# Two-layer hybrid attention and recurrence step with squared-ReLU feed-forward

A Trainium2 kernel in Tile, and a series of changes to it. Each change is traced through the code, then its result is given.

The kernel runs two layers over 1056 tokens held in two halves of 512 and 544 columns: a mixer, an output projection with residual, and a feed-forward block. Matrix operands are split into a high and a low F32R part and multiplied in three matmuls that accumulate in PSUM; the up projection uses seven Winograd products, and `load_u` applies the rectified square to values read back from DRAM. Every elementwise operation and DMA is queued as an `Op` that takes its edges from `conflicts` over earlier accesses of the same tile, and `advance` issues it in modelled time, while a matmul is issued at its call once its operands have ended. `fresh` hands the accesses of the tile that leaves a ring to the tile that takes its place, so slot reuse is ordered by the same edges. `slack` changes only the priority among operations that are already ready.

## The inputs

The reference program's inputs, by name, type and shape:

~~~text
x_prompt: float32 [1, 1024, 1024]
x_sample: float32 [8, 4, 1024]
cache_k: float32 [2, 8, 128, 2, 64]
cache_v: float32 [2, 8, 128, 2, 64]
state_hgrn: float32 [2, 8, 4, 128, 128]
attn_norm: float32 [2, 1024]
w_in: float32 [2, 1024, 2816]
att_sinks: float32 [2, 8]
hgrn_lower_bounds: float32 [2, 512]
hgrn_out_norm: float32 [2, 128]
w_o: float32 [2, 1024, 1024]
mlp_norm: float32 [2, 1024]
w_up: float32 [2, 1024, 4096]
w_down: float32 [2, 4096, 1024]
final_norm: float32 [1024]
~~~

## The kernel

This version passes the check below. Parts that the changes do not touch are left out, as marked.

~~~python
import itertools
from contextlib import ExitStack
import concourse.bass as bass
import concourse.tile as tile
from concourse import mybir
from concourse._compat import with_exitstack
F32 = mybir.dt.float32
F32R = mybir.dt.float32r
U8 = mybir.dt.uint8
AF = mybir.ActivationFunctionType
ALU = mybir.AluOpType
AX = mybir.AxisListType
PSUM = bass.MemoryType.PSUM
P = 128
D = 1024
KD = D // P
NP = 1024
NS = 32
T = NP + NS
DEPTH = 2
NB = 8
DFF = 4096
IN_W = 2816
EPS = 1e-6
NEG = -1e30
HALF = [(0, 512), (512, 544)]
CHUNK = [[(0, 512)], [(0, 272), (272, 272)]]
LATENCY = 0.0
STEP = 0.1
SLACK = 6.0
TSW = 1.5
URGENT = 6.0
SUMS = 20.0
LP = 2
AB = 2
HB = 2
AS = 0.0
HS = 0.0
LO = 0
PER = 1
KEY_E = 'V'
PRD_E = 'G'
QRY_E = 'V'
RAW = 3
E = mybir.EngineType
ENGINES = {E.PE, E.Activation, E.DVE, E.Pool, E.SP}
NPRE = 4
RP = 4
TAIL = [(0, (0, 512)), (1, (0, 352)), (1, (352, 192))]
LEVELS = [1, 2, 4, 8, 16, 32, 64]
SWAP = [*range(8, 16), *range(8), *range(16, 32)]
FG = 4
WINO = [("A11", "B11"), ("S3", "T3"), ("S2", "T2"), ("A12", "B21"), ("S1", "T1"), ("S4", "B22"), ("A22", "T4")]
MORD = [0, 4, 1, 5, 2, 6, 3, 7]
NG = DFF // (P * FG)
UNIT = KD * P
ORDER = [[('f', 0), ('h', 0), ('i', 0), ('k', 0), ('v', 0), ('q', 0), ('f', 1), ('g', 0), ('h', 1), ('i', 1), ('q', 1), ('g', 1), ('q', 2), ('f', 2), ('h', 2), ('i', 2), ('q', 3), ('g', 2), ('f', 3), ('h', 3), ('i', 3), ('g', 3)], [('k', 0), ('v', 0), ('i', 0), ('q', 0), ('f', 0), ('h', 0), ('g', 0), ('q', 1), ('f', 1), ('h', 1), ('q', 2), ('i', 1), ('g', 1), ('f', 2), ('q', 3), ('h', 2), ('g', 2), ('i', 2), ('f', 3), ('h', 3), ('g', 3), ('i', 3)]]
# ... lines 58 to 63 left out
):
    nc = tc.nc
    TE = nc.tensor
    clock, slack, port = [0.0], [0.0], [0.0]
    state, rings, engines, count = {}, {}, [], itertools.count()
    def key(x):
        n = x.tensor.name
        return (n, x.offset) if n.startswith(("xd", "mixd", "ud")) else n
    def extent(x):
        if x.tensor.name.startswith(("xd", "mixd", "ud")):
            return 0, 1, 0, 1
        (step, n), rest = x.ap[0], x.ap[1:]
        lo, p = x.offset % step, x.offset // step
        return lo, lo + 1 + sum((c - 1) * d for d, c in rest), p, p + n
    def conflicts(x, write):
        a = state[key(x)] = [e for e in state.get(key(x), []) if e[1].end is None or e[1].end > clock[0]]
        lo, hi, p, q = extent(x)
        return [op for (l, h, r, t), op, w in a if (write or w) and l < hi and lo < h and r < q and p < t]
    def access(x, write, op):
        state.setdefault(key(x), []).append((extent(x), op, write))
    def ended(ops):
        return all(op.end is not None and op.end <= clock[0] for op in ops)
    def fresh(t, ring, bufs):
        r = rings.setdefault(ring, [])
        r.append(key(t[:, 0:1]))
        if len(r) > bufs:
            state[r[-1]] = [((0, 1 << 30, 0, P), op, False) for _, op, _ in state.get(r.pop(0), [])]
        return t
    def slot(ring, bufs, n=1):
        r = rings.get(ring, [])
        return all(ended(e[1] for e in state.get(k, [])) for k in r[:max(n - bufs + len(r), 0)])
    def there(x):
        return ended(op for _, op, w in state.get(key(x), []) if w)
    class Op:
        def __init__(self, eng, ins, outs, emit, cost, after=(), port=False):
            self.eng, self.emit, self.cost, self.end, self.port = eng, emit, cost, None, port
            self.prio, self.est, self.left, self.wake = clock[0] + slack[0], clock[0], 0, []
            self.seq = next(count)
            for op in {op for x in ins for op in conflicts(x, False)} | {
                    op for x in list(outs) + list(after) for op in conflicts(x, True)}:
                if op.end is None:
                    op.wake.append(self)
                    self.left += 1
                else:
                    self.est = max(self.est, op.end)
            for x in ins:
                access(x, False, self)
            for x in outs:
                access(x, True, self)
            if not self.left:
                eng.ready.append(self)
        def start(self, t):
            if self.port:
                t = max(t, port[0])
            self.eng.at, self.end = self.eng.take(t, self.cost())
            if self.port:
# ... lines 120 to 122 left out
            for op in self.wake:
                op.est = max(op.est, self.end)
                op.left -= 1
                if not op.left:
                    op.eng.ready.append(op)
    def advance(t):
        while True:
            first, eng = min(((max(e.at, min(op.est for op in e.ready)), i) for i, e in enumerate(engines) if e.ready),
                             default=(1e9, None))
            if first > t:
                return first
            eng = engines[eng]
            min((op for op in eng.ready if op.est <= first), key=lambda op: (op.prio + eng.extra(op), op.seq)).start(first)
    def drain(keys=None):
        while any(e.ready for e in engines) and (keys is None or any(
                op.end is None for k in keys for _, op, _ in state.get(k, []))):
            advance(advance(clock[0]))
    class Pool:
        def __init__(self, name, side="left"):
            self.guard = tc.tile_pool(name=name, bufs=1, reuse_waits="tile", side=side)
            self.pool, self.keys, self.used = self.guard.__enter__(), [], False
        def tile(self, *args, **kw):
            t = self.pool.tile(*args, **kw)
            self.keys.append(key(t[:, 0:1]))
            return t
        def busy(self):
            return not all(ended(e[1] for e in state.get(k, [])) for k in self.keys)
        def close(self):
            drain(self.keys)
            self.guard.__exit__(None, None, None)
    class Engine:
        def __init__(self, eng, cost, latency):
            self.eng, self.cost, self.at, self.ready, self.latency = eng, cost, 0.0, [], latency + LATENCY
            engines.append(self)
        def take(self, t, d):
            return t + d, t + d + self.latency
        def extra(self, op):
            return 0.0
        def __getattr__(self, op):
            f = getattr(self.eng, op)
            def call(*args, **kw):
                outs = [x for x in (kw["out"] if "out" in kw else args[0], kw.get("accum_out")) if x is not None]
                ins = [x for k, x in kw.items() if k not in ("out", "accum_out") and hasattr(x, "tensor")]
                shared = self is G or self is V and op not in ALONE and not any(
                    x.tensor.name.startswith(PSUM_TILES) for x in ins + outs)
                o = Op(self, ins, outs, lambda: f(*args, **kw), lambda: self.cost(op, outs[0], kw), port=shared)
                o.func = kw.get("func")
            return call
    class Scalar(Engine):
        table = None
        def extra(self, op):
            return TSW if op.func in TABLES and op.func != self.table else 0.0
    class Queue(Engine):
        def take(self, t, d):
            return t + d, t + d + 2.1
    def cols(x):
        n = 1
        for d in x.shape[1:]:
            n *= d
        return n
    TABLES = (AF.Exp, AF.Sigmoid, AF.Sqrt)
    ALONE = ("reciprocal", "tensor_reduce", "stream_shuffle", "memset")
    PSUM_TILES = ("acc", "sps", "tps", "aops", "ssps", "stps", "sops", "kvs", "dg", "lv", "ktp", "ktsp", "kv", "so",
                  "hops", "otp", "osp", "onp", "ksp", "vtp", "vsp", "hvp", "hvsp", "ssp")
    def act_cost(op, out, kw):
        t = 0.1 + 0.83e-3 * cols(out) + (0.18 if "accum_out" in kw else 0.0)
        if kw["func"] in TABLES and kw["func"] != S.table:
            S.table = kw["func"]
            t += 1.28
        return t
    V = Engine(nc.vector, lambda op, out, kw: 0.06 + cols(out if op != "tensor_reduce" else kw["in_"]) * (
        6.3e-3 if op == "reciprocal" else 0.7e-3 if op in ("tensor_scalar", "tensor_copy") else 1.05e-3), 0.13)
    S = Scalar(nc.scalar, act_cost, 0.14)
    G = Engine(nc.gpsimd, lambda op, out, kw: 0.05 + cols(out) * (2.3e-3 if op == "tensor_tensor" else 1.37e-3), 0.08)
    DQ = Queue(nc.sync, None, 0.0)
    EN = dict(V=V, S=S, G=G)
    PE_ = EN[PRD_E]
    KE, QE = EN[KEY_E], EN[QRY_E]
    def dma(out, in_, after=()):
        own = lambda x: [x] if not x.tensor.name.startswith("o_") else []
        Op(DQ, own(in_), own(out), lambda: nc.sync.dma_start(out=out, in_=in_),
           lambda: 0.05 + cols(out) * out.shape[0] * 4 / 3.6e5, after).func = None
    const = ctx.enter_context(tc.tile_pool(name="const", bufs=1))
    wpool = ctx.enter_context(tc.tile_pool(name="wpool", bufs=2))
    act = ctx.enter_context(tc.tile_pool(name="act", bufs=16))
    psA = ctx.enter_context(tc.tile_pool(name="psA", bufs=2, space=PSUM))
    psM = ctx.enter_context(tc.tile_pool(name="psM", bufs=4, space=PSUM))
    dram = ctx.enter_context(tc.tile_pool(name="dram", bufs=1, space=bass.MemoryType.DRAM))
    ctx.enter_context(tc.manual_schedule(engines=ENGINES))
    def mx(name, own=False):
        tag, bufs = (name, 1) if own else ("mx", 4)
        return fresh(psM.tile([P, 512], F32, tag=tag, name=name, bufs=bufs), tag, bufs)
    def load_const(src, shape, name, dt=F32):
        t = const.tile(list(shape), dt, name=name)
        dma(out=t, in_=src)
        return t
    eps_t = const.tile([P, 1], F32, name="eps_t")
    V.memset(eps_t, EPS)
    qbd = const.tile([P, 2, 4, 2, 4, 4], F32, name="qbd")
    G.memset(qbd, 0.0)
    carry = const.tile([P, 4, P], F32, name="carry")
    ones_r = const.tile([P, P], F32R, name="ones_r")
# ... lines 225 to 227 left out
    rstd = [const.tile([P, n], F32, name=f"rstd{h}") for h, (_, n) in enumerate(HALF)]
    lmask = const.tile([P, 7 * 128], U8, name="lmask")
    slmask = const.tile([NS, 2, 16], U8, name="slmask")
    xd = [xt] + [dram.tile([KD, P, T], F32, name=f"xd{l}") for l in range(1, DEPTH)]
    mixd = [dram.tile([KD, P, T], F32, name=f"mixd{l}") for l in range(DEPTH)]
    ud = [dram.tile([DFF // P, P, T], F32, name=f"ud{l}") for l in range(DEPTH)]
    class Done:
        def __init__(self, end):
            self.end = end
    def tensor(t, out, ins, first, emit):
        wait = [op for x in ins for op in conflicts(x, False)] + (conflicts(out, True) if first else [])
        wait = [op for op in wait if not isinstance(op, Done)]
        while any(op.end is None for op in wait):
            advance(advance(clock[0]))
        clock[0] = max([op.end for op in wait] + [clock[0]]) + t
        advance(clock[0])
        emit()
# ... lines 245 to 248 left out
    def mm(out, lhsT, rhs, **kw):
        n, m = cols(rhs), out.shape[0]
        t = max(256, n) * 4.25e-4 + 0.0094 if rhs.dtype == F32R else max(
            0.224 * m / P, n * {64: 1.04e-3, 32: 0.58e-3}.get(m, 1.75e-3))
        tensor(t, out, [lhsT, rhs], kw["start"], lambda: TE.matmul(out, lhsT, rhs, **kw))
    def tp(out, in_, idn):
        tensor(0.11, out, [in_], True, lambda: TE.transpose(out, in_, idn))
    class Lane:
        def __init__(self, gens=(), banks=1, slack=0.0):
            self.q, self.done, self.need, self.banks, self.slack = list(gens), 0, [], banks, slack
        def add(self, gen):
            self.q.append(gen)
        def ready(self):
            return self.q and all(there(x) for x in self.need if x is not None) and slot("mx", 4, self.banks)
# ... lines 263 to 273 left out
    def spawn(gen):
        tasks.append(Lane([gen]))
        return tasks[-1]
# ... lines 277 to 292 left out
    def view(t, offset, *dims):
        a = t[:, 0:1]
        return bass.AP(a.tensor, a.offset + offset, [list(a.ap[0])] + [list(d) for d in dims])
    def split(src, name, tag, pool, shape, scale=None):
        hi = fresh(pool.tile(shape, F32R, tag=tag, name=name + "h"), tag, 16)
        lo = fresh(pool.tile(shape, F32R, tag=tag, name=name + "l"), tag, 16)
        sc = 1.0 if scale is None else scale
        S.activation(out=hi, in_=src, func=AF.Identity, scale=sc)
        V.scalar_tensor_tensor(
            out=lo, in0=src, scalar=sc, in1=hi.bitcast(F32), op0=ALU.mult, op1=ALU.subtract)
        return hi, lo
    class Weights:
        def __init__(self):
            self.src, self.raw, self.until, self.units, self.index, self.parts = [], [], [], [], {}, []
            self.last, self.s2 = 1 << 30, None
        def add(self, key, src, kt):
            self.index[key] = len(self.units)
            self.until.append(len(self.units))
            self.units.append((2, kt, [len(self.src)]))
            self.src.append(src)
        def add_pair(self, key, *srcs):
            n = len(self.units)
            for i, (piece, *_) in enumerate(WINO):
                self.index[(*key, i)] = n + i
                self.units.append((1, piece, [len(self.src), len(self.src) + 1]))
            self.until += [n + 5, n + 6]
            self.src += srcs
        def load(self, cut=1, then=()):
            raw = fresh(wpool.tile([P, UNIT], F32, tag="wraw", name="wraw", bufs=RAW), "wraw", RAW)
# ... lines 322 to 327 left out
        def may_load(self):
            i = len(self.raw)
            return i < len(self.src) and (i < RAW or self.until[i - RAW] < len(self.parts))
        def split(self, eng):
# ... lines 332 to 334 left out
            tiles = lambda: [fresh(wpool.tile([P, 512], F32R, tag=t, name=t, bufs=6), t, 6) for t in ("whi", "wlo")]
            def two(hi, lo, x):
                S.activation(out=hi, in_=x, func=AF.Copy)
                eng.tensor_tensor(out=lo, in0=x, in1=hi.bitcast(F32), op=ALU.subtract)
            if isinstance(kind, str):
# ... lines 340 to 344 left out
                elif kind == "S2":
                    self.s2 = fresh(wpool.tile([P, 512], F32, tag="ws", name="ws", bufs=1), "ws", 1)
# ... lines 347 to 361 left out
        def split_last(self):
            n = UNIT // FG
            while len(self.parts) < len(self.units):
# ... lines 365 to 368 left out
                for o in range(0, UNIT, 512):
                    hi, lo = (fresh(act.tile([P, 512], F32R, tag="A0", name="wl"), "A0", 16) for _ in range(2))
# ... lines 371 to 374 left out
        def reach(self, j, eng=V):
            while len(self.parts) <= min(j, self.last - 1, len(self.units) - 1):
                while len(self.raw) <= self.units[len(self.parts)][2][-1]:
                    self.load()
                self.split(eng)
        def get(self, key, b=0, room=6, oldest=None):
            j = self.index[key]
            i, n = j if oldest is None else oldest, 0
            while i < len(self.units) and n + self.units[i][0] <= room:
                n += self.units[i][0]
                i += 1
            self.reach(i - 1)
            while self.may_load():
                self.load()
            return [tuple(t[:, b * P:(b + 1) * P] for t in p) for p in self.parts[j]]
    wide = [False]
    def bank(own=True):
        return fresh(psA.tile([P, 512], F32, tag="acc", name="acc"), "acc", 2) if own else mx("acc")
    def part(acc, w, x, k, o=0, n=512):
        for i, (a, b) in enumerate(((0, 0), (0, 1), (1, 0))):
            mm(acc[:, :n], w[k][a], x[k][b][:, o:o + n], start=(k == 0 and i == 0),
               stop=(k == len(w) - 1 and i == 2))
    def product(acc, w, x, o=0, n=512):
        for k in range(len(w)):
            part(acc, w, x, k, o, n)
            if k % PER == PER - 1 and k < len(w) - 1:
                yield
    def dense(w, x, chunk, evac, need=None, acc=None):
        o, n = chunk
        if acc is None:
            while not slot("acc", 2) and not (wide[0] and slot("mx", 4)):
                yield
            acc = bank(slot("acc", 2))
            yield from product(acc, w, x, o, n)
        while need is not None and not rstd_ok[need]:
            yield
        slack[0] = -URGENT
        evac(acc[:, :n], o, n)
        slack[0] = 0.0
        yield
    rstd_ok = [False, False]
    def reciprocal(x):
        n = x.shape[-1]
        for o in range(0, n, n // RP):
            V.reciprocal(out=x[:, o:o + n // RP], in_=x[:, o:o + n // RP])
    class Norm:
        def __init__(self, pool, h, chunks=None, ring=None, direct=0, share=False):
            self.h, self.chunks, self.direct, self.share = h, chunks or CHUNK[h], direct, share
            self.o, self.n = self.chunks[0][0], sum(n for _, n in self.chunks)
            self.ring = ring or (lambda name, bufs, dt=F32: fresh(
                pool.tile([P, 544], dt, tag=name, name=name, bufs=bufs), name, bufs))
            self.ss = []
            rstd_ok[h] = False
        def add(self, k, x):
            x = x[:, self.o:self.o + self.n]
            new = k < 2 or k >= KD + 1 - self.direct
            sq = (self.ring("ss", 2) if k < 2 else self.ring("tmp", 3))[:, :self.n]
            if self.share and k % 2:
                G.tensor_tensor(out=sq, in0=x, in1=x, op=ALU.mult)
            else:
                S.activation(out=sq, in_=x, func=AF.Square)
            if new:
                self.ss.append(sq)
            else:
                (V if k % 2 or self.share else G).tensor_tensor(out=self.ss[k % 2], in0=self.ss[k % 2], in1=sq, op=ALU.add)
        def finish(self):
            ss, h = self.ss, self.h
            if not self.direct:
                V.tensor_tensor(out=ss[1], in0=ss[0], in1=ss[1], op=ALU.add)
                hi, lo = (self.ring("tmp", 3, F32R)[:, :self.n] for _ in range(2))
                S.activation(out=hi, in_=ss[1], func=AF.Copy)
                V.tensor_tensor(out=lo, in0=ss[1], in1=hi.bitcast(F32), op=ALU.subtract)
                ss = [hi, lo]
            yield ss
            for o, n in self.chunks:
                ps = mx("ssp")
                for i, t in enumerate(ss):
                    mm(ps[:, :n], ones if self.direct else ones_r, t[:, o - self.o:o - self.o + n], start=(i == 0), stop=(i == len(ss) - 1))
                S.activation(out=rstd[h][:, o:o + n], in_=ps[:, :n], func=AF.Sqrt, scale=1.0 / D, bias=eps_t)
                reciprocal(rstd[h][:, o:o + n])
            rstd_ok[h] = True
    def make_xg(xt, g, h, k):
        return split(xt[k][h], f"xg{h}", f"A{h}", act, [P, HALF[h][1]], scale=g[:, k:k + 1])
    poolR = Pool("init", "right")
    W = Weights()
# ... lines 460 to 473 left out
    def x_tiles(pool):
        return [[pool.tile([P, n], F32, name=f"xT{k}_{h}", tag=f"xT{k}_{h}") for h, (_, n) in enumerate(HALF)]
                for k in range(KD)]
    poolR.used = True
    xT0 = x_tiles(poolR)
    def load_x(k, h):
        base, n = HALF[h]
        dma(out=xT0[k][h], in_=xt[k, :, base:base + n])
# ... lines 482 to 492 left out
    lm_t = poolR.tile([P, 7 * 128], F32, name="lm_t", tag="lm_t")
# ... lines 494 to 507 left out
    slm_t = poolR.tile([NS, 2, 16], F32, name="slm_t", tag="slm_t")
# ... lines 509 to 511 left out
    nsink = const.tile([P, DEPTH, 4, 2], F32, name="nsink")
    V.tensor_scalar(out=nsink, in0=sink_t, scalar1=-1.0, scalar2=None, op0=ALU.mult)
    nsrow = const.tile([P, DEPTH], F32, name="nsrow")
    V.tensor_scalar(out=nsrow, in0=srow_t, scalar1=-1.0, scalar2=None, op0=ALU.mult)
    lb = const.tile([P, DEPTH, 4], F32, name="lb")
    om = const.tile([P, DEPTH, 4], F32, name="om")
    pe = const.tile([P, DEPTH, 4], F32, name="pe")
    pmx = const.tile([P, 4], F32, name="pmx")
# ... lines 520 to 569 left out
    def wait(need, gen):
        yield need
        yield from gen
    def mixer(l, xg, pre, before):
        poolH, poolA = Pool(f"hg{l}"), None
        att0, hg0 = att.done, hg.done
        def tile_of(pool):
            def t(tag, bufs=1, shape=None, name=None, dt=F32):
                return fresh(pool().tile(shape or [P, 544], dt, tag=tag, name=name or tag, bufs=bufs), tag, bufs)
            return t
# ... lines 580 to 585 left out
        def split_mix(k, h, t):
            n = HALF[h][1]
            mixhl[h][k] = split(t[:, :n], f"mx{h}", f"A{h}", act, [P, n])
        samples = []
        def load_mix(k, h):
            base, n = HALF[h]
            t = tH("mixH", 2, name="mixL")
            dma(out=t[:, :n], in_=mixd[l][k, :, base:base + n], after=samples if h == 1 and k < 4 else ())
            split_mix(k, h, t)
        def spill_mix(k, h, t, n):
            base = HALF[h][0]
            dma(out=mixd[l][k, :, base:base + n], in_=t[:, :n])
        def stored(k, h):
            if free[h]:
                load_mix(k, h)
            else:
                spilled[h].append(k)
        def put_mix(k, h, t):
            if free[h]:
                split_mix(k, h, t)
            else:
                spill_mix(k, h, t, HALF[h][1])
                spilled[h].append(k)
        def set_free(h):
            free[h] = True
            for k in spilled[h]:
                load_mix(k, h)
# ... lines 613 to 923 left out
        for h in range(2):
# ... lines 925 to 938 left out
            def k_work(z, h=h):
# ... lines 940 to 952 left out
                if h == 1:
# ... lines 954 to 958 left out
                    tp(ps[:, 2 * P:3 * P], k[:, 384:512], ident)
                    S.activation(out=kts, in_=ps[:NS, P:2 * P], func=AF.Copy)
                    S.activation(out=ktp, in_=ps[:, 2 * P:3 * P], func=AF.Copy)
                    dma(out=nkp[l], in_=ktp)
                    new_cache(nks, ck, kts)
            def new_cache(dst, src, new):
                dma(out=dst[l, :, 0:124, :], in_=src[l, :, 4:128, :])
                for b in range(NB):
                    dma(out=dst[l, b, 124:128, :], in_=new[4 * b:4 * b + 4, :])
            def v_work(z, h=h):
                yield [z]
                vt = tA("vt", 2, [P, 4, P])
                ps = mx("vtp")
                for c in range(4):
                    tp(ps[:, c * P:(c + 1) * P], z[:, c * P:(c + 1) * P], ident)
                S.activation(out=vt, in_=ps.rearrange("p (c e) -> p c e", c=4), func=AF.Copy)
                kv[h] = vt
                if h == 1:
                    vs = tA("vs", 1, [NS, P])
                    ps = mx("vsp")
                    tp(ps[:NS, 0:P], z[:, 512:544], ident)
                    S.activation(out=vs, in_=ps[:NS, 0:P], func=AF.Copy)
                    kv["vs"] = vs
                    dma(out=nvp[l], in_=vt[:, 3, :])
                    new_cache(nvs, cv, vs)
            def hv_work(z, s, h=h):
# ... lines 985 to 987 left out
                for c in range(4):
                    tp(ps[:, c * P:(c + 1) * P], z[:, c * P:(c + 1) * P], ident)
                S.activation(out=hv, in_=ps.rearrange("p (c e) -> p c e", c=4), func=AF.Copy)
                if h == 1:
                    zrep = z[:, 0:P]
# ... lines 993 to 997 left out
                    tp(ps[:, 0:P], zrep, ident)
                    S.activation(out=hvs, in_=ps[:NS, 0:P], func=AF.Copy)
                    S.activation(out=vst, in_=ps[:, 0:P], func=AF.Copy)
                    V.tensor_tensor(out=vst[64:128], in0=ps[64:128, 0:P], in1=vst[64:128].bitcast(F32),
                                    op=ALU.subtract)
                    s["hvs"], s["vst"] = hvs, vst
                s["hv"] = hv
            heads, zuse = [{} for _ in range(4)], []
            for i, (kind, m) in enumerate(ORDER[h]):
# ... lines 1007 to 1014 left out
                if poolA is None and kind in "kvq":
                    while before.used or (l and before.busy()):
                        yield
                    before.close()
# ... lines 1019 to 1021 left out
                def ev(ps, o, w):
                    V.tensor_tensor(out=z[:, o:o + w], in0=ps, in1=rstd[h][:, o:o + w], op=ALU.mult)
                w = W.get((l, h, kind, m))
                for chunk in CHUNK[h]:
# ... lines 1026 to 1034 left out
                elif kind == "q":
# ... lines 1036 to 1039 left out
                    for j in range(2):
                        r, ro = slice(j * 64, j * 64 + 64), slice(64 - j * 64, 128 - j * 64)
                        S.activation(out=q[r, j, :], in_=qt[r, :512], func=AF.Copy)
                        V.tensor_tensor(out=q[ro, j, :], in0=qt[r, :512], in1=q[r, j, :].bitcast(F32),
                                        op=ALU.subtract)
                        if h == 1:
                            V.tensor_copy(
                                out=qbd[r, :, :, j, m, :].rearrange("p g b t -> p (g b) t"),
                                in_=qt[r, 512:544].rearrange("p (b t) -> p b t", t=4))
                    def chain(h=h, m=m, q=q):
                        while ("k", h) not in kv or h not in kv:
                            yield
                        yield [q, kst, kv[h]]
                        yield from attention(h, m, q)
                        if h == 1 and m == 3:
                            yield from sample_attention()
# ... lines 1056 to 1068 left out
                    def chain(h=h, m=m, s=s):
                        yield [s["q"], s["k"]]
                        yield from hgrn(h, m, s)
# ... lines 1072 to 1081 left out
        def finish_att():
            while att.done - att0 < 8:
                yield
            poolA.close()
        def finish_hg():
            while hg.done - hg0 < 8 or states[-1].q:
                yield
            poolH.close()
        def half1_done():
            while None in mixhl[0]:
                yield
        return finish_att, finish_hg, half1_done, mixhl
    def main():
        xg, pre, before = [[], []], [], poolR
        for l in range(DEPTH):
# ... lines 1097 to 1099 left out
            while len(pre) < 2 and att.done < 8 * l + 8:
                while not slot("acc", 2):
                    yield
                pre.append(bank())
                yield from product(pre[-1], W.get((l, 0, "o", MORD[len(pre) - 1])), mixhl[0])
                yield
# ... lines 1106 to 1108 left out
            ldt = lambda: fresh(poolX.tile([P, 544], F32, tag="tmp", name="xl", bufs=1), "xl", 1)
            wide[0] = False
            xg2 = []
            def o_proj(h):
                base, n = HALF[h]
                norm, got = Norm(poolU, h, ring=uring) if h else None, []
                def late():
                    while not rstd_ok[0]:
                        yield
                    for m in range(KD):
                        while len(got) <= m:
                            yield
                        norm.add(m, got[m])
                    yield from norm.finish()
                if h:
                    spawn(late())
                for m in MORD:
                    w = W.get((l, h, "o", m))
                    xl = ldt()
                    dma(out=xl[:, :n], in_=xd[l][m, :, base:base + n])
                    def ev(ps, o, w_):
                        V.tensor_tensor(out=xT[m][h][:, o:o + w_], in0=ps, in1=xl[:, o:o + w_], op=ALU.add)
                    for chunk in CHUNK[h]:
                        yield from dense(w, mixhl[h], chunk, ev, None, pre.pop(0) if pre else None)
                    got.append(xT[m][h])
                    if h and m >= 4:
                        slack[0] = SUMS / 2
                        sums(1, m - 4)
                        slack[0] = 0.0
                if h:
                    slack[0] = 0
                    more_sums(1)
                    slack[0] = 0.0
            wino = [{}, {}]
            tsum = {}
            def slots(h, names, tag, bufs, pool):
                n = HALF[h][1]
                for t in names:
                    wino[h][t] = [fresh(pool.tile([P, n], F32R, tag=f"{tag}{h}", name=f"x{h}{t}", bufs=bufs), f"{tag}{h}", bufs)
                                  for _ in range(4)]
            def operand(h, t):
                c = HALF[h][1] // 2
                return [(x[:, 0:c], x[:, c:2 * c]) for x in wino[h][t]]
            def two(h, t, k, src, scale=None):
                hi, lo = operand(h, t)[k]
                if scale is None:
                    S.activation(out=hi, in_=src, func=AF.Copy)
                    V.tensor_tensor(out=lo, in0=src, in1=hi.bitcast(F32), op=ALU.subtract)
                else:
                    S.activation(out=hi, in_=src, func=AF.Identity, scale=scale)
                    V.scalar_tensor_tensor(out=lo, in0=src, scalar=scale, in1=hi.bitcast(F32), op0=ALU.mult, op1=ALU.subtract)
            def gain(k):
                return mn_t[:, l, k:k + 1]
            def quarters(h, k):
                c = HALF[h][1] // 2
                return [xT[j][h][:, o:o + c] for j in (k, k + 4) for o in (0, c)]
            def sums(h, k):
                if not k:
                    slots(h, ("B11", "T3", "T2"), "B", 12, poolU)
                c = HALF[h][1] // 2
                x11, x12, x21, x22 = quarters(h, k)
                two(h, "B11", k, x11, gain(k))
                if k % 2 == 0:
                    tsum[h] = fresh(poolU.tile([P, 544], F32, tag="ts", name="ts", bufs=3), "ts", 3)
                t1 = tsum[h, k] = tsum[h][:, k % 2 * 272:k % 2 * 272 + c]
                V.tensor_tensor(out=t1, in0=x12, in1=x11, op=ALU.subtract)
                S.activation(out=t1, in_=t1, func=AF.Identity, scale=gain(k))
                b12 = utile("p1")[:, :c]
                S.activation(out=b12, in_=x12, func=AF.Identity, scale=gain(k))
                for t, y, f in (("T3", b12, b12), ("T2", t1, utile("U2")[:, :c])):
                    V.scalar_tensor_tensor(out=f, in0=x22, scalar=gain(k + 4), in1=y, op0=ALU.mult, op1=ALU.subtract)
                    two(h, t, k, f)
            def more_sums(h):
                slots(h, ("B21", "T1", "B22", "T4"), "A", 16, act)
                for k in range(4):
                    two(h, "B21", k, quarters(h, k)[2], gain(k + 4))
                for k in range(4):
                    two(h, "T1", k, tsum[h, k])
                for k in range(4):
                    two(h, "B22", k, quarters(h, k)[3], gain(k + 4))
                for k in range(4):
                    _, _, x21, x22 = quarters(h, k)
                    f = (ldt() if h else utile("U2"))[:, :x21.shape[-1]]
                    V.tensor_tensor(out=f, in0=x21, in1=x22, op=ALU.subtract)
                    V.scalar_tensor_tensor(out=f, in0=f, scalar=gain(k + 4), in1=tsum[h, k], op0=ALU.mult, op1=ALU.add)
                    two(h, "T4", k, f)
            def utile(t, dt=F32):
                return fresh(poolU.tile([P, 544], dt, tag=t, name=t, bufs=1), t, 1)
            turn = dict(ss=itertools.cycle(("u12", "u22")), tmp=itertools.cycle(("u11", "u21")))
            def uring(name, bufs, dt=F32):
                return utile(next(turn[name]), dt)
            yield from o_proj(0)
            yield from finish_hg()
            poolU = Pool(f"mlp{l}")
            norm = Norm(poolU, 0, ring=uring)
            for k in range(4):
                slack[0] = SUMS
                sums(0, k)
                slack[0] = 0.0
                for m in (k, k + 4):
                    norm.add(2 * k + (m > k), xT[m][0])
            spawn(norm.finish())
            slack[0] = SUMS
            more_sums(0)
            slack[0] = 0.0
            yield from o_proj(1)
            us = {}
            def load_u(f):
                tag, bufs, pool = ("A", 16, act) if (f + 8) % 14 < 8 else ("B", 12, poolU)
                us[f] = []
                slack[0] = SLACK
                for h, (base, n) in enumerate(HALF):
                    hi, lo = (fresh(pool.tile([P, n], F32R, tag=f"{tag}{h}", name=f"u{p}", bufs=bufs), f"{tag}{h}", bufs)
                              for p in "hl")
                    r = fresh(poolU.tile([P, 544], F32, tag="ts", name="ur", bufs=3), "ts", 3)[:, :n]
                    dma(out=r, in_=ud[l][f, :, base:base + n], after=[ud[l][f, :, base + n // 2:base + n]])
                    V.scalar_tensor_tensor(out=r, in0=r, scalar=0.0, in1=rstd[h], op0=ALU.max, op1=ALU.mult)
                    S.activation(out=r, in_=r, func=AF.Square)
                    S.activation(out=hi, in_=r, func=AF.Copy)
                    V.tensor_tensor(out=lo, in0=r, in1=hi.bitcast(F32), op=ALU.subtract)
                    us[f].append((hi, lo))
                slack[0] = 0.0
            def up():
                pairs = NG * FG // 2
                steps = [(0, h, i) for h, i in [(0, i) for i in range(6)] + [(1, 0), (1, 1), (1, 2), (0, 6)] + [
                    (1, i) for i in range(3, 7)]]
                steps += [(p, h, i) for p in range(1, pairs) for i in range(7) for h in range(2)]
                units = [W.index[l, "up", p, i] for p, _, i in steps]
                banks, tiles = {}, {}
                for n, (p, h, i) in enumerate(steps):
                    base, width = HALF[h]
                    c = width // 2
                    w, x = W.get((l, "up", p, i), oldest=min(units[n:n + 20])), operand(h, WINO[i][1])
                    own = "hops" if h else "aops"
                    while not (slot(own, 1) if i == 1 else slot("acc", 2) or slot("mx", 4)):
                        yield
                    acc = mx(own, 1) if i == 1 else bank(slot("acc", 2))
                    acc = banks[h, i] = acc[:, :c]
                    for k in range(4):
                        part(acc, w, x, k, 0, c)
                        if k < 3:
                            yield
                    def tile_(t):
                        if (p, t) not in tiles:
                            tiles[p, t] = utile(t)
                        return tiles[p, t][:, 272 * h:272 * h + c]
                    def add(t, ps, y):
                        V.tensor_tensor(out=tile_(t), in0=ps, in1=tile_(y), op=ALU.add)
                    def put(t):
                        o = (int(t[2]) - 1) * c
                        dma(out=ud[l][2 * p + int(t[1]) - 1, :, base + o:base + o + c], in_=tile_(t))
                    while i >= 2 and not rstd_ok[1]:
                        yield
                    slack[0] = -URGENT
                    if i == 0:
                        S.activation(out=tile_("p1"), in_=acc, func=AF.Copy)
                    elif i == 2:
                        add("U2", acc, "p1")
                        add("u21", banks[h, 1], "U2")
                    elif i == 3:
                        add("u11", acc, "p1")
                        put("u11")
                    elif i == 4:
                        add("u12", acc, "U2")
                        add("u22", acc, "u21")
                        put("u22")
                    elif i == 5:
                        add("u12", acc, "u12")
                        put("u12")
                    elif i == 6:
                        add("u21", acc, "u21")
                        put("u21")
                    slack[0] = 0.0
                    if p == pairs - 1 and h == 1 and i < 3:
                        load_u(2 * i)
                        load_u(2 * i + 1)
                    yield
            def down(g):
# ... lines 1287 to 1297 left out
                for rep, m, (h, chunk) in order:
                    base, n = HALF[h]
                    w = W.get((l, "down", g, rep, m // 2), m % 2)
                    def ev(ps, o, w_):
                        V.tensor_tensor(out=xT[m][h][:, o:o + w_], in0=xT[m][h][:, o:o + w_], in1=ps, op=ALU.add)
                    yield from dense(w, [u[h] for u in xu], chunk, ev)
                    if last:
                        after(h, chunk, m)
            norms = {}
            def after(h, chunk, m):
                o, n = chunk
                c = slice(o, o + n)
                if l < DEPTH - 1:
                    if o + n < HALF[h][1]:
                        return
                    if m == 0:
                        norms[h] = Norm(poolU, h, ring=uring)
                        xg[h] = []
                    xg[h].append(make_xg(xT, an_t[:, l + 1], h, m))
                    norms[h].add(m, xT[m][h])
                    base, n = HALF[h]
                    dma(out=xd[l + 1][m, :, base:base + n], in_=xT[m][h])
                    if m == KD - 1:
                        spawn(norms[h].finish())
                    return
                i = TAIL.index((h, chunk))
                if m == 0:
                    norms[i] = Norm(poolU, h, [chunk], direct=3 if i == 2 else 0, ring=uring if i < 2 else (
                        lambda name, bufs: fresh(act.tile([P, 544], F32, tag="A1", name=name), "A1", 16)))
                norms[i].add(m, xT[m][h])
                def fin(norm):
# ... lines 1329 to 1331 left out
                    for k0 in range(0, KD, per):
                        ks = range(k0, min(k0 + per, KD))
                        y = fresh(act.tile([P, 544], F32, tag="A1", name="y"), "A1", 16)
                        for j, k in enumerate(ks):
                            yk = y[:, j * n:(j + 1) * n]
                            if k % 3 == 1:
                                G.tensor_tensor(out=yk, in0=xT[k][h][:, c], in1=rstd[h][:, c], op=ALU.mult)
                            else:
                                V.scalar_tensor_tensor(out=yk, in0=xT[k][h][:, c], scalar=fn_t[:, k:k + 1],
                                                       in1=rstd[h][:, c], op0=ALU.mult, op1=ALU.mult)
                        dma(out=yt[k0:ks[-1] + 1, :, t0:t0 + n].rearrange("k p t -> p k t"),
                            in_=y[:, 0:len(ks) * n].rearrange("p (k t) -> p k t", t=n))
                    slack[0] = 0.0
# ... lines 1345 to 1353 left out
            if l < DEPTH - 1:
                pre, before = [bank()], poolX
                yield from product(pre[0], W.get((l + 1, 0, *ORDER[0][0])), xg[0])
                yield
            while tasks or poolU.busy():
                yield
            poolU.close()
        poolX.close()
    run(main())
    drain()
def _order():
    import numpy as np
    p = np.arange(1024).reshape(2, 4, 128)
    return np.concatenate([p[:, :2], p[:, 2:, ::-1]], axis=1).reshape(-1)
def _constants():
# ... lines 1369 to 1371 left out
    c = np.arange(128)[None, :]
    own, rev = np.where(c <= r, 0.0, NEG), np.where(c >= r, 0.0, NEG)
    nr, rn = np.where(c + r >= 127, 0.0, NEG), np.where(c + r <= 127, 0.0, NEG)
    amask = np.concatenate([rn, own, nr, rev, own, rev], axis=1).astype(f)
    row_b, row_t = r // 32, r % 4
    new = np.arange(32)[None, :]
# ... lines 1378 to 1405 left out
def kernel(**inputs):
# ... lines 1407 to 1418 left out
    rows = [64 * hd + i for m in range(4) for hd in (m, m + 4) for i in range(64)] + list(range(512, 1024))
    blocks = lambda w, n: w.reshape(w.shape[0], -1, 128, w.shape[2] // n, n).transpose(0, 3, 2, 1, 4).reshape(
        w.shape[0], w.shape[2] // n, 128, -1)
    ck = a["cache_k"].reshape(2, 8, 128, 128)
    per_part = lambda w: w.reshape(w.shape[0], -1, 128).transpose(2, 0, 1)
    heads = np.array([[m, m + 4] for m in range(4)])
    row_head = np.array([4 * j + m for _ in range(4) for j in range(2) for m in range(4) for _ in range(4)])
# ... lines 1426 to 1443 left out
    args = [nc.dram_tensor(k, v.shape, mybir.dt.from_np(v.dtype), kind="ExternalInput").ap()
            for k, v in arrays.items()]
    args += [nc.dram_tensor("o_" + k, s, F32, kind="ExternalOutput").ap() for k, s in outs]
# ... lines 1447 to 1459 left out
~~~

## The check

Each version is built for the chip and then run in the instruction-level simulator with its race detector on. The run must end, and the outputs must be finite and agree with the reference within bounds. A version can fail by a data race (a PSUM bank conflict among them), a semaphore race, a deadlock, NaN or inf, wrong values, a read of memory that it has not written, or a refusal by the build. The simulator fills memory that was never written with NaN and refuses most reads of bytes that still belong to an earlier tile. Tile gives a tile its slot at its first write; tiles of one tag take their slots in the order in which the code first writes them, while other ready work may be reordered; a deadlock over slots is found when the kernel is built.

## Change 1, to the kernel above

~~~diff
--- before.py
+++ after.py
@@ -1132,13 +1132,9 @@
                         yield from dense(w, mixhl[h], chunk, ev, None, pre.pop(0) if pre else None)
                     got.append(xT[m][h])
                     if h and m >= 4:
-                        slack[0] = SUMS / 2
                         sums(1, m - 4)
-                        slack[0] = 0.0
                 if h:
-                    slack[0] = 0
                     more_sums(1)
-                    slack[0] = 0.0
             wino = [{}, {}]
             tsum = {}
             def slots(h, names, tag, bufs, pool):
~~~

The change removes the `slack[0]` assignments around `sums(1, m - 4)` and `more_sums(1)` in `o_proj`, so their operations are queued with the slack already in force. Two things are to be checked: whether the edges from `conflicts` alone order every reuse of the `ldt()` buffer between residual loads and T4 scratch, and whether first writes to tiles of tags `A1` and `B1` still come in an order their slots allow.

`dense` leaves `slack[0]` at 0.0, so `sums(1, m - 4)` now queues at 0 instead of 10, and `more_sums(1)` at the 0 it already had. The number enters only `self.prio`, by which `advance` picks among ops in `ready`; an op gets there once `left` is 0. Each `ldt()` call after the first pops the single key of ring `xl` and gives its accesses to the new tile. By then the load and the chunk adds of `ev`, or the three V ops and one S op of a T4 scratch, are queued. The new tile's first access is a write, which conflicts with all of them, so the edges alone order the reuse.

`slots` takes 12 `B1` tiles for 12 slots. The 16 `A1` tiles follow the 16 of `mixhl[1]`, whose readers are the matmuls of `o_proj(1)`, all issued before `more_sums(1)` is called. Each new `A1` tile inherits one distinct predecessor, so every first write finds an unused slot or one whose accesses have all been issued, whatever the priorities.

Verdict: it passes the check.

Result: the version passed the check.

## Change 2, on top of change 1

~~~diff
--- before.py
+++ after.py
@@ -1184,7 +1184,7 @@
                     two(h, "B22", k, quarters(h, k)[3], gain(k + 4))
                 for k in range(4):
                     _, _, x21, x22 = quarters(h, k)
-                    f = (ldt() if h else utile("U2"))[:, :x21.shape[-1]]
+                    f = ldt()[:, :x21.shape[-1]]
                     V.tensor_tensor(out=f, in0=x21, in1=x22, op=ALU.subtract)
                     V.scalar_tensor_tensor(out=f, in0=f, scalar=gain(k + 4), in1=tsum[h, k], op0=ALU.mult, op1=ALU.add)
                     two(h, "T4", k, f)
@@ -1198,15 +1198,11 @@
             poolU = Pool(f"mlp{l}")
             norm = Norm(poolU, 0, ring=uring)
             for k in range(4):
-                slack[0] = SUMS
                 sums(0, k)
-                slack[0] = 0.0
                 for m in (k, k + 4):
                     norm.add(2 * k + (m > k), xT[m][0])
             spawn(norm.finish())
-            slack[0] = SUMS
             more_sums(0)
-            slack[0] = 0.0
             yield from o_proj(1)
             us = {}
             def load_u(f):
~~~

The change takes the T4 scratch of `more_sums` from `ldt()` for both halves and removes the `SUMS` slack around `sums(0, k)` and `more_sums(0)`. Two things are to be checked: whether each `ldt()` tile of `more_sums(0)` is read in full before `o_proj(1)` loads the next `xl` into that slot, and whether `sums(0, k)` and `more_sums(0)` are ordered by `conflicts` independently of `prio`.

`more_sums(0)` is a plain function without a yield, and it returns before `yield from o_proj(1)` starts. For each of its four T4 tiles it queues a V subtraction, a V `scalar_tensor_tensor` in place, then the S copy and the V subtraction of `two`, all before the next `ldt()`. Ring `xl` has one slot, so the first `ldt()` of `o_proj(1)` inherits the accesses of the last scratch's four operations over the full extent. `dma(out=xl[:, :n], ...)` writes, conflicts with each one, and stays out of `ready` until they have started. Those four read `xT` of half 0, `tsum`, the gains and tiles that they write themselves, nothing that `o_proj(1)` produces, so the wait cannot turn back on itself.

`tsum[h, k]` is written in `sums` by a V subtraction and an S scaling. The T1 copies and the T4 `scalar_tensor_tensor` read that range, so `left` counts each of those writers that has not started. `p1` and `U2` pass between iterations through `fresh` in the same way. `prio` is compared only inside `ready`, after these edges are met.

Verdict: it passes the check.

Result: the version passed the check.

## Change 3, to the kernel above

~~~diff
--- before.py
+++ after.py
@@ -1220,12 +1220,10 @@
                 for h, (base, n) in enumerate(HALF):
                     hi, lo = (fresh(pool.tile([P, n], F32R, tag=f"{tag}{h}", name=f"u{p}", bufs=bufs), f"{tag}{h}", bufs)
                               for p in "hl")
-                    r = fresh(poolU.tile([P, 544], F32, tag="ts", name="ur", bufs=3), "ts", 3)[:, :n]
-                    dma(out=r, in_=ud[l][f, :, base:base + n], after=[ud[l][f, :, base + n // 2:base + n]])
-                    V.scalar_tensor_tensor(out=r, in0=r, scalar=0.0, in1=rstd[h], op0=ALU.max, op1=ALU.mult)
-                    S.activation(out=r, in_=r, func=AF.Square)
-                    S.activation(out=hi, in_=r, func=AF.Copy)
-                    V.tensor_tensor(out=lo, in0=r, in1=hi.bitcast(F32), op=ALU.subtract)
+                    raw = lo.bitcast(F32)
+                    dma(out=raw, in_=ud[l][f, :, base:base + n], after=[ud[l][f, :, base + n // 2:base + n]])
+                    S.activation(out=hi, in_=raw, func=AF.Copy)
+                    V.tensor_tensor(out=lo, in0=raw, in1=hi.bitcast(F32), op=ALU.subtract)
                     us[f].append((hi, lo))
                 slack[0] = 0.0
             def up():
~~~

The change makes `load_u` load `ud` directly into `lo` through a bitcast and split it there, dropping the `ur` tile, the max-and-`rstd` step and the square. Two things are to be checked: whether the values stored in `ud` by `put` are already those that `down` must multiply, and whether `lo` can hold `raw` until both `hi` and the in-place subtraction have read it.

In `up`, `put` stores `tile_(t)`, and those tiles come only from `S.activation(out=tile_("p1"), in_=acc, func=AF.Copy)` and from `add`, which sums PSUM banks with earlier tiles. The activation operands of those products are built from quarters of `xT` scaled by `gain`, with no `rstd`. So `ud` holds the plain up projection u, and the deleted lines were where `load_u` formed max(u, 0) times `rstd` and squared it. Now `hi` is a copy of u and `lo` is its remainder. For u = -2 and `rstd` = 0.5 the down product should get 0 and gets -2; for u = 2 it should get 1 and gets 2. This place fails.

`lo.bitcast(F32)` has the same four bytes per element. The DMA writes it, S reads it into `hi`, and the V subtraction reads `hi`, so it follows the S read and then overwrites each element in its own position. The storage holds. `ev` adds the wrong product into `xT`, which layer 1 and the output `yt` inherit.

Verdict: it gives wrong values.

Result: the version gave wrong values.

~~~text
output 0 (1, 1024, 1024): relative error 1.096e+00 (under 2e-2 is asked for); farthest at (0, 925, 888): 76.64932250976562 for -54.73527145385742
output 1 (8, 4, 1024): relative error 1.093e+00 (under 2e-2 is asked for); farthest at (0, 3, 54): 58.98375701904297 for -43.98334503173828
output 2 (2, 1, 128, 2, 64): relative error 5.837e-01 (under 2e-2 is asked for); farthest at (1, 0, 105, 1, 42): 0.43254461884498596 for -3.1498568058013916
output 3 (2, 1, 128, 2, 64): relative error 5.856e-01 (under 2e-2 is asked for); farthest at (1, 0, 127, 0, 62): 0.9944739937782288 for -2.4956140518188477
output 4 (2, 1, 4, 128, 128): relative error 6.070e-01 (under 2e-2 is asked for); farthest at (1, 0, 1, 8, 82): -1.0145467519760132 for 1.064415693283081
[cut]
~~~

## Change 4, on top of change 2

~~~diff
--- before.py
+++ after.py
@@ -30,7 +30,6 @@
 SLACK = 6.0
 TSW = 1.5
 URGENT = 6.0
-SUMS = 20.0
 LP = 2
 AB = 2
 HB = 2
@@ -1231,11 +1230,9 @@
                     base, width = HALF[h]
                     c = width // 2
                     w, x = W.get((l, "up", p, i), oldest=min(units[n:n + 20])), operand(h, WINO[i][1])
-                    own = "hops" if h else "aops"
-                    while not (slot(own, 1) if i == 1 else slot("acc", 2) or slot("mx", 4)):
+                    while not slot("acc", 2) and not slot("mx", 4):
                         yield
-                    acc = mx(own, 1) if i == 1 else bank(slot("acc", 2))
-                    acc = banks[h, i] = acc[:, :c]
+                    acc = banks[h, i] = bank(slot("acc", 2))[:, :c]
                     for k in range(4):
                         part(acc, w, x, k, 0, c)
                         if k < 3:
~~~

The change deletes the constant `SUMS` and lets step `i == 1` of `up` take its bank from `acc` or `mx` instead of `hops` or `aops`. Two things are to be checked: whether `banks[h, 1]` keeps its PSUM slot until `add("u21", banks[h, 1], "U2")` has read it, and whether `mx` can still supply `ssp` to `Norm.finish` while `up` waits for `rstd_ok[1]`.

`slot` calls a bank free once every access in its `state` list has ended. At `i == 1` no branch queues a reader, so `banks[h, 1]` lists only its matmuls until step `i == 2` of that half queues `add("u21", banks[h, 1], "U2")`. For p = 0 those two steps are adjacent. From p = 1 they run `for i in range(7) for h in range(2)`. The `i == 0` banks are emptied into `p1`, and (1, 0, 1) and (1, 1, 1) take both `acc` slots. At (1, 0, 2), `slot("acc", 2)` sees `banks[0, 1]` with ended matmuls and grants a third tile.

Its first matmul needs one of two slots. `banks[0, 1]` is released by the `u21` add, which needs `U2`, computed from this third tile. `banks[1, 1]` is released after (1, 1, 2), whose matmuls come later on PE, and `tc.manual_schedule(engines=ENGINES)`, with `E.PE` in `ENGINES`, keeps PE's instructions in the order in which the kernel wrote them. No slot can come free.

For `ssp`, `up` waits at (0, 0, 2) with at most two unread banks, leaving at least two of four `mx` slots.

Verdict: it deadlocks.

Result: the version deadlocked.

~~~text
DeadlockException: Deadlock detected!
Tile acc_6621 (needed by I-6623, InstMatmult from kernel.py::252) is waiting for a slot of tag 'acc' (without tag= or offset=, a tile's tag is its name) of pool 'psA' (bufs=2); all of that tag's slots are held by acc_6589, acc_6605.
If the tiles on a line above must be live at the same time, raise bufs= for their tag or give some of them another tag.
  line 1436, in kernel: with tile.TileContext(nc) as tc:
~~~

## Change 5, to the kernel above

~~~diff
--- before.py
+++ after.py
@@ -1208,9 +1208,7 @@
                 for m in (k, k + 4):
                     norm.add(2 * k + (m > k), xT[m][0])
             spawn(norm.finish())
-            slack[0] = SUMS
             more_sums(0)
-            slack[0] = 0.0
             yield from o_proj(1)
             us = {}
             def load_u(f):
~~~

The change removes the `SUMS` slack around `more_sums(0)`, so its operations are queued at zero slack while those of `sums(0, k)` keep theirs. Two things are to be checked: whether the T1 and T4 operations remain behind the `sums(0, k)` writes of `tsum[h, k]` that they read, and whether first writes to the `A0` tiles from `slots` come in an order that the tag's slots allow.

`sums(0, k)` queues its ops at clock + 20 and `more_sums(0)` now at clock + 0, but `prio` is compared only among ops in `ready`. `tsum[h, k]` is written by a V subtraction and then scaled in place by S. When T1 and T4 are constructed, `conflicts` returns any of those writers that has not started, `left` counts it, and the reader joins `ready` only from the writer's `start`. An earlier priority therefore cannot move T1 or T4 ahead of the data. The T4 scratch in `U2` likewise inherits the T2 accesses of `sums(0, 3)` through `fresh`.

`slots` asks for 4 names times 4 tiles, 16 in tag `A0` with 16 slots. Their predecessors are the 8 pairs of `mixhl[0]`, read by the matmuls of `o_proj(0)`; `tensor` calls `emit()` before it returns, and `yield from o_proj(0)` is finished here. Each new tile inherits a different predecessor's accesses, so its first write is issued behind all of them. B21, T1, B22 and T4 may be first written in any order with a slot for each.

Verdict: it passes the check.

Result: the version passed the check.
